# A change to a kernel

A Trainium2 kernel in Tile. Each change is traced through the code before it is run; then its result is given, and at the end why.

## The inputs

From the reference program:

~~~python
D_MODEL = 1024
BATCH = 1
SEQ = 256
DEPTH = 2
GRID_W = 64
CHUNK = 128
EPS = 1e-6
MIX_WIDTH = D_MODEL
RET_HEADS = 8
RET_DH = (MIX_WIDTH // 2) // RET_HEADS
RET_WIDTH = RET_HEADS * RET_DH
ROPE_BASE = 10000.0
NA_HEADS = 8
NA_DH = (MIX_WIDTH // 2) // NA_HEADS
NA_WIDTH = NA_HEADS * NA_DH
NA_WIN_R = 8
NA_WIN_C = 16
NA_QBLK = 16
AB_IN_DIM = 4 * RET_WIDTH + 3 * NA_WIDTH
SSD_INNER = 2 * D_MODEL
SSD_HEADDIM = 64
SSD_HEADS = SSD_INNER // SSD_HEADDIM
SSD_GROUPS = 4
SSD_HPG = SSD_HEADS // SSD_GROUPS
SSD_STATE = 128
SSD_CONV = 5
SSD_XBC = SSD_INNER + 2 * SSD_GROUPS * SSD_STATE
SSD_IN_DIM = SSD_INNER + SSD_XBC + 2 * SSD_HEADS
FFN_DIM = 2816
FFN_CONV = 3
N_EVEN = (DEPTH + 1) // 2
N_ODD = DEPTH // 2
DEPTH_2 = 1
HEAD_DIM = 64
MOBA_HEADS = 8
NSA_HEADS = 8
NSA_GROUPS = 2
NSA_HPG = NSA_HEADS // NSA_GROUPS
N_HEADS_TOTAL = MOBA_HEADS + NSA_HEADS
MOBA_WIDTH = MOBA_HEADS * HEAD_DIM
NSA_WIDTH = NSA_HEADS * HEAD_DIM
NSA_KV_WIDTH = NSA_GROUPS * HEAD_DIM
def setup_inputs(seed=0):
    out = dict(first_inputs(seed))
    for name, value in second_inputs(seed + 1).items():
        if name != "x":
            out[name + "_2"] = value
    return out
def setup_inputs(seed=0):
    import zlib
    import numpy as np
    out = dict(_drawn_inputs(seed))
    spreads = {}
    factors = {'c_conv_b': 3.436,
     'norm_w_2': 5.67,
     'q_norm_a_2': 8.0,
     'k_norm_a_2': 8.0,
     'q_norm_b_2': 8.0,
     'k_norm_cmp_2': 8.0,
     'k_norm_sel_2': 8.0,
     'k_norm_win_2': 8.0,
     'cmp_pos_k_2': 8.0,
     'cmp_w1_k_2': 4.325,
     'cmp_w2_k_2': 4.534,
     'cmp_pos_v_2': 8.0,
     'rel_bias_2': 3.754}
    for name, (base, spread) in spreads.items():
        noise = np.random.default_rng([zlib.crc32(name.encode()), seed]).standard_normal(out[name].shape)
        drawn = base * np.exp(spread * noise) if base else spread * noise
        out[name] = jnp.asarray(drawn.astype(out[name].dtype))
    for name, factor in factors.items():
        out[name] = (out[name] * factor).astype(out[name].dtype)
    return out
~~~

## The kernel

This version passes the check below. Parts that the changes do not touch are left out, as marked.

~~~python
import math
from contextlib import ExitStack
import numpy as np
import concourse.bass as bass
import concourse.tile as tile
from concourse import mybir
from concourse._compat import with_exitstack
import concourse._compat as _compat
def _warn_once_fixed(msg, *args, **kwargs):
    kwargs.pop("level", None)
_compat.warn_once_per_call_stack = _warn_once_fixed
_compat.log.warn_once_per_call_stack = _warn_once_fixed
try:
    import concourse.bass as _b
    _b.log.warn_once_per_call_stack = _warn_once_fixed
except Exception:
    pass
F32 = mybir.dt.float32
F32R = mybir.dt.float32r
BF = mybir.dt.bfloat16
AF = mybir.ActivationFunctionType
OP = mybir.AluOpType
AX = mybir.AxisListType
S = 256
D = 1024
FFN = 2816
EPS = 1e-6
NEG = -1e30
WU = 1072
AH = [200, 700]
TAGS = {"raw": 4, "whi": 5, "wlo": 5, "big": 18, "att": 12, "sq": 2, "xn": 2, "yc": 3, "pj": 3, "qtr": 6,
        "gain": 2, "sm": 16, "st": 12, "cw": 2}
PTAGS = {"acc": 2, "o": 2, "sc": 4}
class Program:
    LOOK = 64
    FUNCS = {"Exp": ("e",), "Tanh": ("e", "s", "g"), "Silu": ("s",), "Gelu_apprx_tanh": ("g",)}
    LAT = {"PE": 200, "DVE": 150, "ACT": 150, "POOL": 150, "DMA": 100}
    LAT_PE = 270
    LAT_SAME = {"PE": 0, "DVE": 130, "ACT": 140, "POOL": 60}
    def __init__(self, tc):
        self.tc, self.nc = tc, tc.nc
        self.ops, self.tiles, self.tags = [], {}, {}
        self.masks = {}
        self.shift, self.ahead = 0, AH[1]
    def pool(self, pool, tag, bufs):
        self.tags[tag] = {"pool": pool, "bufs": bufs, "queue": []}
    def tile(self, tag, shape, dtype, name):
        t = self.tags[tag]["pool"].tile(list(shape), dtype, name=name, tag=tag, bufs=self.tags[tag]["bufs"])
        pitch = 1
        for s in shape[1:]:
            pitch *= s
        self.tiles[t.tensor.name] = {"tag": tag, "pitch": pitch, "w": [], "r": [], "ops": [],
                                     "whole": t.space != bass.MemoryType.SB}
        self.tags[tag]["queue"].append(t.tensor.name)
        return t
    def region(self, ap):
        name = getattr(ap.tensor, "name", None)
        info = self.tiles.get(name)
        if info is None:
            return None
        if info["whole"]:
# ... lines 62 to 65 left out
        mask = self.masks.get(key)
        if mask is None:
            offs, run = [off], 1
            inner = dims[1:]
            if inner and inner[-1][0] == 1:
                run = inner[-1][1]
                inner = inner[:-1]
# ... lines 73 to 80 left out
    def add(self, eng, method, args, kw):
        aps = [a for a in list(args) + list(kw.values()) if isinstance(a, bass.AP)]
        out = kw["out"] if "out" in kw else args[0]
        outs = [out] + ([kw["accum_out"]] if kw.get("accum_out") is not None else [])
        ins = [a for a in aps if not any(a is o for o in outs)]
        if method == "matmul" and not kw.get("start", True):
            ins.append(out)
        i = len(self.ops)
        deps = set()
        reads = [r for r in map(self.region, ins) if r]
        writes = [r for r in map(self.region, outs) if r]
        for n, a, b, m in reads:
            for j, a2, b2, m2 in self.tiles[n]["w"]:
                if a < b2 and a2 < b and m & m2:
                    deps.add(j)
        for n, a, b, m in writes:
            t = self.tiles[n]
            for kind in ("w", "r"):
                keep = []
                for e in t[kind]:
                    j, a2, b2, m2 = e
                    if a < b2 and a2 < b and m & m2:
                        deps.add(j)
                        if a <= a2 and b2 <= b and not m2 & ~m:
                            continue
                    keep.append(e)
                t[kind] = keep
        deps.discard(i)
        names = {r[0] for r in reads + writes}
        for r in reads:
            self.tiles[r[0]]["r"].append((i,) + r[1:])
        for r in writes:
            self.tiles[r[0]]["w"].append((i,) + r[1:])
        for n in names:
            self.tiles[n]["ops"].append(i)
        e, cost, size, busy = self.price(eng, method, out, ins, kw, args)
        func = self.FUNCS.get(str(args[2]).split(".")[-1]) if method == "activation" else None
        self.ops.append({"eng": e, "call": (eng, method, args, kw), "deps": deps, "cost": cost, "size": size,
                         "busy": busy, "func": func, "tiles": names, "key": len(self.ops) + self.shift,
                         "ahead": self.ahead})
    def price(self, eng, method, out, ins, kw, args):
# ... lines 122 to 129 left out
        if eng == "PE":
# ... lines 131 to 135 left out
            return eng, passes * (max(c, out.shape[0] / 1.2) + 2.5), 0, passes * c
        ptr = sum(1 for a in ins if a.shape[-1] == 1 and len(a.shape) == 2 and n > 1)
        big = [a for a in ins if not (a.shape[-1] == 1 and len(a.shape) == 2)]
        psum = any(a.space == bass.MemoryType.PSUM for a in ins)
        if eng == "ACT":
            c = n / 1.2 + (51 if psum else 93) + 93 * ptr
            if kw.get("accum_out") is not None:
                c += 93
        elif eng == "DVE":
            nin = n
            for a in big:
# ... lines 147 to 149 left out
                nin = max(nin, k)
            fast = method in ("tensor_copy", "tensor_scalar", "memset") and not psum and len(big) <= 1
            c = nin / (1.92 if fast else 0.96) + 68 + 61 * (ptr > 0)
            if method == "reciprocal":
# ... lines 154 to 160 left out
    def run(ap):
        n = 1
        for st, k in reversed([tuple(x) for x in (ap.ap if ap.space == bass.MemoryType.DRAM else ap.ap[1:])]):
            if st != n and k > 1:
                break
            n *= k
        return n
# ... lines 168 to 176 left out
        def lat(a, b):
            if a == b:
                return self.LAT_SAME.get(a, 0)
            return self.LAT_PE if b == "PE" and a != "SP" else self.LAT[a]
# ... lines 181 to 198 left out
        def offer(i):
            for n in ops[i]["tiles"]:
                if n in alive:
                    continue
                tag = self.tiles[n]["tag"]
                if tile_pos[n] != tag_next[tag] or not tag_free[tag]:
                    parked[tag].setdefault(n, []).append(i)
                    return
            heapq.heappush(avail[ops[i]["eng"]], (prio[i], i))
        def unpark(tag):
            k = tag_next[tag]
            q = queues[tag]
            if k < len(q) and tag_free[tag] and q[k] in parked[tag]:
                for i in parked[tag].pop(q[k]):
                    offer(i)
        def tile_time(o, t):
            for n in o["tiles"]:
                if n not in alive:
                    f = tag_free[self.tiles[n]["tag"]]
                    t = max(t, min(f) if f else 0)
            return t
# ... lines 220 to 294 left out
    def pe_before(self, i):
        while i and self.ops[i]["eng"] != "PE":
            i -= 1
        return i
    def priority(self):
        return [o["key"] for o in self.ops]
    def emit(self):
        nc = self.nc
        eng = {"PE": nc.tensor, "ACT": nc.scalar, "DVE": nc.vector, "POOL": nc.gpsimd, "SP": nc.sync}
        order = self.schedule()
        with self.tc.manual_schedule():
            for i in order:
                e, method, args, kw = self.ops[i]["call"]
                getattr(eng[e], method)(*args, **kw)
class Engine:
    def __init__(self, prog, name):
        self.prog, self.name = prog, name
    def __getattr__(self, method):
        return lambda *a, **k: self.prog.add(self.name, method, a, k)
@with_exitstack
def build(ctx: ExitStack, tc: tile.TileContext, A: dict, out: bass.AP):
    P = Program(tc)
    PE, ACT, DVE, POOL, SP = (Engine(P, n) for n in ("PE", "ACT", "DVE", "POOL", "SP"))
    SB, PS, DR = bass.MemoryType.SB, bass.MemoryType.PSUM, bass.MemoryType.DRAM
    sbuf = ctx.enter_context(tc.tile_pool(name="sbuf", bufs=1))
    psum = ctx.enter_context(tc.tile_pool(name="psum", bufs=1, space=PS))
    dram = ctx.enter_context(tc.tile_pool(name="dram", bufs=1, space=DR))
# ... lines 322 to 325 left out
    def one(shape, name, dtype=F32, pool=None):
        P.pool(pool or sbuf, name, 1)
        return P.tile(name, shape, dtype, name)
    def big(name, shape=(128, 1024), dtype=F32):
        return P.tile("big", shape, dtype, name)
    def half(name, shape=(128, 512), dtype=F32, tag="att"):
        return P.tile(tag, shape, dtype, name)
    def quarter(name, shape=(128, 256), dtype=F32):
        return P.tile("qtr", shape, dtype, name)
    def small(name, n, p=128, tag="sm"):
        return P.tile(tag, (p, n), F32, name)
    def bank(tag, name):
        return P.tile(tag, (128, 512), F32, name)
    def brow(ap, n):
        return bass.AP(tensor=ap.tensor, offset=ap.offset, ap=[[0, 128], [1, n]])
    xt = [one((128, D), f"xt{i}") for i in range(2)]
    xin = A["x"].rearrange("b (t p) d -> p (b t) d", p=128)
    for tt in range(2):
        SP.dma_start(xt[tt], xin[:, tt])
    ident = one((128, 128), "ident")
    SP.dma_start(ident, A["c_ident"])
    mhalf = one((128, 8), "mhalf")
    DVE.memset(mhalf, -0.5)
    share = [0.0, 0.0]
    def load_w(w, k0, nk, c0, n):
        per = max(1, WU // n)
        parts = []
        for a in range(0, nk, per):
            b = min(nk, a + per)
            sz = (b - a) * n
            raw = P.tile("raw", (128, WU), F32, "raw")[:, :sz]
            SP.dma_start(raw.rearrange("p (k n) -> p k n", n=n),
                         w[(k0 + a) * 128:(k0 + b) * 128, c0:c0 + n].rearrange("(k p) n -> p k n", p=128))
            hv = P.tile("whi", (128, WU), F32R, "whi")[:, :sz]
            lv = P.tile("wlo", (128, WU), F32R, "wlo")[:, :sz]
            ACT.activation(hv, raw, AF.Copy)
            share[0] += share[1]
            (POOL if share[0] >= 1 else DVE).tensor_tensor(lv, raw, hv.bitcast(F32), op=OP.subtract)
# ... lines 364 to 366 left out
            for k in range(b - a):
                parts.append((hv[:, k, :], lv[:, k, :]))
        return parts
    def mm3(ps, sh, sl, mh, ml, start, stop):
        PE.matmul(ps, sh, mh, start=start, stop=False)
        PE.matmul(ps, sh, ml, start=False, stop=False)
        PE.matmul(ps, sl, mh, start=False, stop=stop)
    class Split:
        def __init__(self, name, nk):
            self.h, self.l = [], []
            for k in range(0, nk, 4):
                n = min(4, nk - k)
                self.h.append(big(f"{name}h{k}", (128, n, S), F32R))
                self.l.append(big(f"{name}l{k}", (128, n, S), F32R))
        def __call__(self, k):
            return self.h[k // 4][:, k % 4, :], self.l[k // 4][:, k % 4, :]
        def four(self, k, ts):
            return self.h[k // 4][:, :, ts], self.l[k // 4][:, :, ts]
    def split_to(ps, hl):
        ACT.activation(hl[0], ps, AF.Copy)
        DVE.tensor_tensor(hl[1], ps, hl[0].bitcast(F32), op=OP.subtract)
    def transpose4(src, tag="sc"):
        ps = bank(tag, "tps").rearrange("p (k t) -> p k t", k=4)
        for k in range(4):
            PE.transpose(ps[:, k, :], src[:, k * 128:(k + 1) * 128], ident)
        return ps
    def tsl(tt):
        return slice(tt * 128, (tt + 1) * 128)
    def proj_a(hT, w, c0, n, consumer, k_tiles=8, lead=False):
        ps = [bank("acc", "pa"), bank("acc", "pa")]
        if lead:
            parts = load_w(w, 0, k_tiles, c0, n)
            for tt in range(2):
                for k in range(k_tiles):
                    h, lo = hT(k)
                    mm3(ps[tt][:, :n], h[:, tsl(tt)], lo[:, tsl(tt)], parts[k][0], parts[k][1],
                        k == 0, k == k_tiles - 1)
            for tt in range(2):
                consumer(tt, ps[tt][:, :n])
            return
        hk = k_tiles // 2
        for k0 in (0, hk):
            parts = load_w(w, k0, hk, c0, n)
            if k0 == 0:
                order = [(i, tt) for i in range(hk) for tt in range(2)]
            else:
                order = [(i, tt) for tt in range(2) for i in range(hk)]
            for i, tt in order:
                h, lo = hT(k0 + i)
                mm3(ps[tt][:, :n], h[:, tsl(tt)], lo[:, tsl(tt)], parts[i][0], parts[i][1],
                    k0 + i == 0, k0 + i == k_tiles - 1)
        for tt in range(2):
            consumer(tt, ps[tt][:, :n])
    def proj_b(hT, w, c0, consumer, tag="acc"):
        ps = bank(tag, "pb").rearrange("p (b t) -> p b t", b=2)
        parts = load_w(w, 0, 8, c0, 256)
        for b in range(2):
            cs = slice(b * 128, (b + 1) * 128)
            for k in range(8):
                h, lo = hT(k)
                mm3(ps[:, b, :], parts[k][0][:, cs], parts[k][1][:, cs], h, lo, k == 0, k == 7)
        consumer(ps)
    def rstd_of(ss, n, scale, eps):
        v = small("rv", n)
        DVE.tensor_scalar(v, ss, scale, eps, op0=OP.mult, op1=OP.add)
        return power(v, n)
    def power(v, n, p=128):
        r = small("rs", n, p)
        POOL.tensor_tensor(r, v, mhalf[:p, :n], op=OP.pow)
        return r
    def gain(ap, name):
        g = P.tile("gain", (128, D), F32, name)
        SP.dma_start(g, brow(ap, D))
        return g
    def rstd_model(parts):
        ss, v = small("ss", 2), small("rv", 1)
        for i, p in enumerate(parts):
            sq = half("sq", tag="sq")
            ACT.activation(sq, p, AF.Square, scale=1.0 / 32, accum_out=ss[:, i:i + 1])
        DVE.scalar_tensor_tensor(v, ss[:, 0:1], EPS, ss[:, 1:2], op0=OP.add, op1=OP.add)
        return power(v, 1)
    def halves(t):
        return [t[:, nh * 512:(nh + 1) * 512] for nh in range(2)]
    def prenorm(hT, g, tt):
        r = rstd_model(halves(xt[tt]))
        for nh in range(2):
            xn = half("xn", tag="xn")
            DVE.scalar_tensor_tensor(xn, halves(xt[tt])[nh], r, halves(g)[nh], op0=OP.mult, op1=OP.mult)
            split_to(transpose4(xn), hT.four(nh * 4, tsl(tt)))
    def postnorm(ps, g, tt):
        r = rstd_model(ps)
        for nh in range(2):
            t = half("xn", tag="xn")
            xs = halves(xt[tt])[nh]
            DVE.scalar_tensor_tensor(t, ps[nh], r, halves(g)[nh], op0=OP.mult, op1=OP.mult)
            (POOL if nh == 0 else DVE).tensor_tensor(xs, xs, t, op=OP.add)
    def between(po, gp, gn, name):
        hT = Split(name, 8)
        for tt in range(2):
            if po is not None:
                postnorm(po.ps[tt], gp, tt)
            prenorm(hT, gn, tt)
        return hT
    class OutProj:
        def __init__(self, src, w, n):
            a, b = [bank("acc", "po") for _ in range(2)], [bank("o", "po") for _ in range(2)]
            self.ps = [[a[tt], b[tt]] for tt in range(2)]
            self.src, self.w = src, w
            self.left = {nh: n for nh in range(2)}
            self.begun = set()
        def seg(self, ks, nhs, last=False):
            ws = {nh: load_w(self.w, ks[0], len(ks), nh * 512, 512) for nh in nhs}
            if last:
                order = [(tt, nh, i) for tt in range(2) for nh in nhs for i in range(len(ks))]
            else:
                order = [(tt, nh, i) for nh in nhs for i in range(len(ks)) for tt in range(2)]
            for nh in nhs:
                self.left[nh] -= len(ks)
            for tt, nh, i in order:
                h, lo = self.src(ks[i])
                mm3(self.ps[tt][nh], h[:, tsl(tt)], lo[:, tsl(tt)], ws[nh][i][0], ws[nh][i][1],
                    (tt, nh) not in self.begun, self.left[nh] == 0 and i == len(ks) - 1)
                self.begun.add((tt, nh))
    def softplus_into(dst, x, p, n):
# ... lines 491 to 503 left out
    def layer0():
# ... lines 505 to 518 left out
        def evac_b(dst, scale, i):
            return lambda ps: ACT.activation(dst[:, 2 * i:2 * i + 2, :], ps, AF.Copy, scale=scale)
        proj_a(hT, w, 3072, 512, lambda tt, ps: ACT.activation(nv[:, tt], ps, AF.Copy), lead=True)
        for i in range(2):
            proj_b(hT, w, 2048 + i * 256, evac_b(nqT, 0.125, i))
        for i in range(2):
            proj_b(hT, w, 2560 + i * 256, evac_b(nkT, 1.0, i))
        rpb = A["ab_na_rpb"]
        P.ahead = AH[0]
        skew = [one((64, 7, 128), f"nask{h}", pool=dram) for h in range(8)]
        for h in range(8):
            SP.dma_start(skew[h][:, :, 0:127],
                         bass.AP(tensor=rpb.tensor, offset=rpb.offset + h * 465 + 4 * 31 - 48,
                                 ap=[[0, 64], [31, 7], [1, 127]]))
        P.ahead = AH[1]
        no = [bank("o", "no") for _ in range(2)]
        sums = [small("nsum", 8, tag="st") for _ in range(2)]
        nmx = [small("nmx", 8, tag="st") for _ in range(2)]
        for h in range(8):
            bt = half("nab", (128, 6, 64), tag="yc")
            for qr in range(2):
                SP.dma_start(bt[64 * qr:64 * qr + 64],
                             bass.AP(tensor=skew[h].tensor, offset=skew[h].offset + 63 + (1 - qr) * 128,
                                     ap=[[895, 64], [128, 6], [1, 64]]))
            POOL.tensor_tensor(bt, bt, namask[:, None, :].to_broadcast([128, 6, 64]), op=OP.add)
            b, p0 = h // 2, 64 * (h % 2)
            sp = bank("sc", "ns").rearrange("p (q t) -> p q t", q=2)
            for qt in range(2):
                PE.matmul(sp[:, qt, :], nqT[p0:p0 + 64, b, tsl(qt)], nkT[p0:p0 + 64, b, :], start=True, stop=True)
            s_ = half("nss", (128, 2, S))
            for qt in range(2):
                DVE.tensor_tensor_reduce(s_[:, qt], sp[:, qt],
                                         bt[:, 2 - 2 * qt:6 - 2 * qt, :].rearrange("p r c -> p (r c)"),
                                         -1.0, 3e38, OP.add, OP.min, accum_out=nmx[qt][:, h:h + 1])
            for qt in range(2):
                ACT.activation(s_[:, qt], s_[:, qt], AF.Exp, bias=nmx[qt][:, h:h + 1], scale=-1.0,
                               accum_out=sums[qt][:, h:h + 1])
            tp = bank("sc", "nt").rearrange("p (k q t) -> p k q t", k=2, q=2)
            for qt in range(2):
                for kt in range(2):
                    PE.transpose(tp[:, kt, qt, :], s_[:, qt, tsl(kt)], ident)
            pt = half("npt", (128, 2, 2, 128))
            ACT.activation(pt, tp, AF.Copy)
            for qt in range(2):
                for kt in range(2):
                    PE.matmul(no[qt][:, h * 64:(h + 1) * 64], pt[:, kt, qt, :], nv[:, kt, h * 64:(h + 1) * 64],
                              start=kt == 0, stop=kt == 1)
        for qt in range(2):
            rs = small("nrs", 8)
            DVE.reciprocal(rs, sums[qt])
            on = half("on", (128, 8, 64), tag="yc")
            DVE.tensor_tensor(on, no[qt].rearrange("p (h d) -> p h d", h=8),
                              rs[:, :, None].to_broadcast([128, 8, 64]), op=OP.mult)
            split_to(transpose4(on.rearrange("p h d -> p (h d)")), cat.four(4, tsl(qt)))
        DVE.tensor_scalar(nl, lgt, -1.0, None, op0=OP.mult)
        softplus_into(lg, nl, 128, 16)
        DVE.tensor_scalar(lg, lg, -1.0, None, op0=OP.mult)
        def rot(dst, scale, i):
            def f(ps):
                xs, t2 = half("xs", (128, 2, S), tag="pj"), half("t2", (128, 2, S), tag="pj")
                ACT.activation(xs, ps, AF.Copy, scale=scale)
                for p in range(0, 128, 32):
                    ACT.activation(t2[p ^ 32:(p ^ 32) + 32], ps[p:p + 32], AF.Copy, scale=scale)
                DVE.tensor_tensor(t2, t2, sinT[:, None, :].to_broadcast([128, 2, S]), op=OP.mult)
                DVE.tensor_tensor(xs, xs, cosT[:, None, :].to_broadcast([128, 2, S]), op=OP.mult)
                DVE.tensor_tensor(dst[:, 2 * i:2 * i + 2, :], xs, t2, op=OP.add)
            return f
        for i in range(2):
            proj_b(hT, w, i * 256, rot(qT, 1.0, i))
        for i in range(2):
            proj_b(hT, w, 512 + i * 256, rot(kT, 0.125, i))
        proj_a(hT, w, 1024, 512, lambda tt, ps: ACT.activation(rv[:, tt], ps, AF.Copy))
        yps = [bank("o", "ry") for _ in range(2)]
        for h in range(8):
            ex = half("ex", (128, 384))
# ... lines 594 to 596 left out
            b, p0 = h // 2, 64 * (h % 2)
            sp = bank("sc", "rs").rearrange("p (l t) -> p l t", l=2)
            for i, lt in enumerate((1, 0)):
                PE.matmul(sp[:, i, :], kT[p0:p0 + 64, b, tsl(lt)], qT[p0:p0 + 64, b, :], start=True, stop=True)
            m = half("rm", (128, 2, S))
            exw = bass.AP(tensor=ex.tensor, offset=ex.offset, ap=[list(ex.ap[0]), [128, 2], [1, S]])
            DVE.tensor_tensor(m, sp, exw, op=OP.mult)
            for jt in range(2):
                for i, lt in enumerate((1, 0)):
                    PE.matmul(yps[jt][:, h * 64:(h + 1) * 64], m[:, i, tsl(jt)], rv[:, lt, h * 64:(h + 1) * 64],
                              start=i == 0, stop=i == 1)
        def rg_evac(tt, ps):
            th = half("th", tag="pj")
            ACT.activation(th, ps, AF.Tanh, scale=0.5)
            DVE.scalar_tensor_tensor(gg[:, tt], th, 1.0, ps, op0=OP.add, op1=OP.mult)
            DVE.tensor_tensor(gg[:, tt], gg[:, tt], gn, op=OP.mult)
        proj_a(hT, w, 1536, 512, rg_evac)
        po = OutProj(cat, A["ab_w_out"], 8)
        po.seg([4, 5, 6, 7], [0])
        for jt in range(2):
            y3 = yps[jt].rearrange("p (h d) -> p h d", h=8)
# ... lines 618 to 633 left out
        po.seg([0, 1, 2, 3], [0, 1], last=True)
        return po, gain(A["norm_mix_post"][0:1], "gpost")
    def ffn(l, po, gpo):
        cwb = P.tile("cw", (128, 4, 44), F32, "cwb")
# ... lines 638 to 642 left out
        def conv(ps, blk, name):
            c = quarter(name)
            ACT.activation(c, ps, AF.Identity, bias=cwb[:, 3, blk:blk + 1], scale=cwb[:, 1, blk:blk + 1])
            DVE.scalar_tensor_tensor(c[:, 1:], ps[:, :S - 1], cwb[:, 0, blk:blk + 1], c[:, 1:],
                                     op0=OP.mult, op1=OP.add)
            DVE.scalar_tensor_tensor(c[:, :S - 1], ps[:, 1:], cwb[:, 2, blk:blk + 1], c[:, :S - 1],
                                     op0=OP.mult, op1=OP.add)
            return c
        def gate(i, ps):
            for b in range(2):
                c = conv(ps[:, b], 2 * i + b, f"cg{b}")
                ACT.activation(c, c, AF.Gelu_apprx_tanh)
                gt.append(c)
        def val(i, ps):
            for b in range(2):
                blk = 2 * i + b
                c = conv(ps[:, b], 22 + blk, "cv")
                DVE.tensor_tensor(c, gt.pop(0), c, op=OP.mult)
                split_to(c, u(blk))
        gt = []
        tp = [bank("sc", "gt").rearrange("p (b t) -> p b t", b=2) for _ in range(2)]
        def turn(tt, ps):
            t = half("gtk", tag="att")
            ACT.activation(t, ps, AF.Copy)
            for k in range(4):
                PE.transpose(tp[k // 2][:, k % 2, tsl(tt)], t[:, tsl(k)], ident)
        proj_a(hT, w, 0, 512, turn, lead=True)
# ... lines 670 to 675 left out
        po = OutProj(u, A["ffn_w_down"][l], 22)
        for k in range(0, 18, 2):
            po.seg([k, k + 1], [0, 1])
        po.seg([18, 19, 20, 21], [0, 1], last=True)
        return po, gain(A["norm_ffn_post"][l:l + 1], "gpost")
    def layer1(po, gpo):
# ... lines 682 to 689 left out
        cwb = P.tile("cw", (128, 6, 24), F32, "cwb")
# ... lines 691 to 698 left out
        for gq in range(4):
# ... lines 700 to 702 left out
        xs, zz, yT = {}, {}, {}
        def in_z(gq, lead=False):
            zz[gq] = big(f"zz{gq}", (128, 2, 8, 64))
            zg = zz[gq].rearrange("p t h d -> p t (h d)")
            def fz(tt, ps):
                th = half("th", tag="pj")
                ACT.activation(th, ps, AF.Tanh, scale=0.5)
                DVE.scalar_tensor_tensor(zg[:, tt], th, 1.0, ps, op0=OP.add, op1=OP.mult)
            proj_a(hT, w, gq * 512, 512, fz, lead=lead)
# ... lines 712 to 724 left out
        for tt in range(2):
            tp = bank("sc", "dtp").rearrange("p (a b) -> p a b", b=64)
            for a in range(2):
                PE.transpose(tp[:, a, :], dta[:, a, tsl(tt)], ident[:64, :64])
            ACT.activation(dtt[:, tt], tp[:, 0:2], AF.Copy)
        cps = bank("sc", "cs")
        for dr in range(2):
            for ch in range(2):
# ... lines 733 to 747 left out
        SP.dma_start(prow.rearrange("a h d c t -> (a h) (d c t)"), pv[0:96])
        bps = bank("sc", "bd").rearrange("p (a b) -> p a b", b=32)
        PE.matmul(bps[:, 0, :], tri[:, 0, :], dtt[:, 1, 1, 0:32], start=True, stop=True)
        PE.matmul(bps[:, 1, :], tri[:, 1, :], dtt[:, 0, 1, 32:64], start=True, stop=True)
# ... lines 752 to 757 left out
        def conv5(ps, blk, dst):
            c = quarter("cx")
            ACT.activation(c, ps, AF.Identity, bias=cwb[:, 5, blk:blk + 1], scale=cwb[:, 2, blk:blk + 1])
            for t in (0, 1, 3, 4):
                d_ = t - 2
                o0, o1 = max(0, -d_), S - max(0, d_)
                DVE.scalar_tensor_tensor(c[:, o0:o1], ps[:, o0 + d_:o1 + d_], cwb[:, t, blk:blk + 1],
                                         c[:, o0:o1], op0=OP.mult, op1=OP.add)
            ACT.activation(dst, c, AF.Silu)
        def bc_block(i):
            def f(ps):
                for b in range(2):
                    j = 2 * i + b
                    conv5(ps[:, b], 16 + j, (bT if j < 4 else cT)[:, j % 4])
            return f
        for i in range(4):
            proj_b(hT, w, 4096 + i * 256, bc_block(i), tag=("acc", "sc")[i % 2])
        def in_x(gq):
            xs[gq] = big(f"xs{gq}", (128, 2, 8, 64))
            xg = xs[gq].rearrange("p t h d -> p t (h d)")
            for i in range(2):
                def f(ps):
                    xc = half("xc", (128, 2, S), tag="pj")
                    for b in range(2):
                        conv5(ps[:, b], 4 * gq + 2 * i + b, xc[:, b])
                    tp = bank("sc", "xt").rearrange("p (t b c) -> p t b c", t=2, b=2)
                    for tt in range(2):
                        for b in range(2):
                            PE.transpose(tp[:, tt, b, :], xc[:, b, tsl(tt)], ident)
                    ACT.activation(xg[:, :, i * 256:(i + 1) * 256].rearrange("p t (b c) -> p t b c", b=2), tp, AF.Copy)
                proj_b(hT, w, 2048 + gq * 512 + i * 256, f, tag=("acc", "sc")[i % 2])
        def bc(ap):
            return ap[:, :, None].to_broadcast([128, 8, 64])
        XENG = (POOL, POOL)
        def ssd_group(gq):
            hs = slice(gq * 8, gq * 8 + 8)
            x_, z_ = xs[gq], zz[gq]
            ng = half("ng")
            SP.dma_start(ng, brow(A["c_norm_g"][:, gq * 512:(gq + 1) * 512], 512))
            cbp = bank("sc", "cb").rearrange("p (l t) -> p l t", l=2)
            for lt in range(2):
                PE.matmul(cbp[:, lt, :], bT[:, gq, tsl(lt)], cT[:, gq, :], start=True, stop=True)
            cbm = half("cbm", (128, 2, 2, 128))
            cbo = quarter("cbo", (128, 2, 128))
            for lt in range(2):
                DVE.tensor_tensor(cbm[:, lt], cbp[:, lt, tsl(lt)][:, None, :].to_broadcast([128, 2, 128]),
                                  tri[:, 0:3:2, :], op=OP.mult)
                ACT.activation(cbo[:, lt], cbp[:, lt, tsl(1 - lt)], AF.Copy)
            xto = []
            for tt in range(2):
                t = half(f"xt{tt}", (128, 8, 64))
                POOL.tensor_tensor(t, x_[:, tt], bc(bd[:, 2 + tt, hs]), op=OP.mult)
                xto.append(t)
            yT[gq] = Split(f"yT{gq}", 4)
            for c in range(2):
                mv = big("mv", (99, 2, 8, 128), BF)
                for i in range(2):
                    SP.dma_start(mv[0:96, i], dm[:, gq])
                    SP.dma_start(mv[96:99, i], prow[:, hs, i, c, :])
                xfb = []
                for dr in range(2):
                    t = half(f"x{dr}", (128, 8, 64))
                    XENG[dr].tensor_tensor(t, x_[:, c], bc(dtt[:, c, 0, dr * 32 + gq * 8:dr * 32 + gq * 8 + 8]), op=OP.mult)
                    xfb.append(t)
                yp = bank("o", "sy")
                for q in range(2):
                    es = []
                    for dr in range(2):
                        tps = bank("sc", "tfb")
                        PE.matmul(tps, pst[:, dr, tsl(c)], mv[:, dr, q * 4:q * 4 + 4, :], start=True, stop=True)
                        e = half("e", (128, 4, 128))
                        ef = e.rearrange("p h j -> p (h j)")
                        ACT.activation(ef, tps, AF.Relu, scale=-1.0)
                        ACT.activation(ef, ef, AF.Exp, scale=-1.0)
                        DVE.tensor_tensor(e, e, cbm[:, c, dr][:, None, :].to_broadcast([128, 4, 128]), op=OP.mult)
                        es.append(e)
                    for hh in range(4):
                        h = q * 4 + hh
                        for dr in range(2):
                            PE.matmul(yp[:, h * 64:(h + 1) * 64], es[dr][:, hh], xfb[dr][:, h],
                                      start=dr == 0, stop=dr == 1)
                of = bank("sc", "of")
                PE.matmul(of, cbo[:, 1 - c], xto[1 - c].rearrange("p h d -> p (h d)"), start=True, stop=True)
                t1 = half("t1", (128, 8, 64), tag="yc")
                POOL.tensor_tensor(t1, x_[:, c], bc(dsk[:, hs]), op=OP.mult)
                t2 = half("t2", (128, 8, 64), tag="xn")
                DVE.tensor_tensor(t2, of.rearrange("p (h d) -> p h d", h=8), bc(bd[:, 1 - c, hs]), op=OP.mult)
                DVE.tensor_tensor(t1, t1, t2, op=OP.add)
                DVE.tensor_tensor(t1, yp.rearrange("p (h d) -> p h d", h=8), t1, op=OP.add)
                DVE.tensor_tensor(t1, t1, z_[:, c], op=OP.mult)
                t1f = t1.rearrange("p h d -> p (h d)")
                ss = small("sss", 1)
                sq = half("sq", tag="sq")
                ACT.activation(sq, t1f, AF.Square, accum_out=ss)
                r = rstd_of(ss, 1, 1.0 / 512, 4 * EPS)
                DVE.scalar_tensor_tensor(t1f, t1f, r, ng, op0=OP.mult, op1=OP.mult)
                split_to(transpose4(t1f), yT[gq].four(0, tsl(c)))
        for gq in range(4):
            in_x(gq)
        share[1] = 0.0
        in_z(1)
        ssd_group(0)
        in_z(2)
        ssd_group(1)
        in_z(3)
        ssd_group(2)
        po = OutProj(lambda k: yT[k // 4](k % 4), A["c_w_out"], 16)
        for k in range(0, 12, 4):
            po.seg(list(range(k, k + 4)), [0])
        ssd_group(3)
        for k in range(0, 12, 4):
            po.seg(list(range(k, k + 4)), [1])
        po.seg([12, 13, 14, 15], [0, 1], last=True)
        return po, gain(A["norm_mix_post"][1:2], "gpost")
    def bias_rows():
        rb, oneh, negrow = half("rb", (32, 16)), half("oneh", (32, 384)), half("negr", (16, 384))
        POOL.dma_start(rb, A["rel_bias_2"])
        POOL.dma_start(oneh, A["c_oneh"])
        POOL.dma_start(negrow, A["c_negrow"])
        bp = bank("sc", "bp")
        PE.matmul(bp[:16, :384], rb, oneh, start=True, stop=True)
        br = half("br", (16, 384))
        DVE.tensor_tensor(br, bp[:16, :384], negrow, op=OP.add)
# ... lines 881 to 886 left out
    def block2(bsk, po, gpo):
        w = A["w_in_2"]
        hT = between(po, gpo, gain(A["norm_w_2"], "gpre"), "b")
        k2 = big("k2")
        cut = iter(np.cumsum([0, 6, 4, 64, 128, 128, 8, 60, 48, 64, 256, 16, 16, 128]).tolist())
        a0 = next(cut)
        def piece():
            nonlocal a0
            a1 = next(cut)
            v = k2[:, a0:a1]
            a0 = a1
            return v
# ... lines 899 to 910 left out
        DVE.tensor_scalar(gk[:, 1:4], nrm[:, 3:6], nrm[:, 2:3], 0.125, op0=OP.mult, op1=OP.mult)
        def normT(dst, sc):
            def f(tt, ps):
                p3 = ps.rearrange("p (h d) -> p h d", h=8)
                sq = half("sq", (128, 8, 64), tag="pj")
                ACT.activation(sq, p3, AF.Square)
                s2 = small("hs2", 8)
                DVE.tensor_reduce(s2, sq, axis=AX.X, op=OP.add)
                r = rstd_of(s2, 8, 1.0 / 64, EPS)
                kn = half("kn", (128, 8, 64), tag="pj")
                DVE.tensor_tensor(kn, p3, r[:, :, None].to_broadcast([128, 8, 64]), op=OP.mult)
                tp = transpose4(kn.rearrange("p h d -> p (h d)"))
                ACT.activation(dst[:, :, tsl(tt)], tp, AF.Copy, scale=1.0 if sc is None else sc)
            return f
        def attn(q, kfun, vfun, bias0, name):
            o = [bank("o", name) for _ in range(2)]
            sums = [small(f"asum{t}", 8, tag="st") for t in range(2)]
            nmx = [small(f"amx{t}", 8, tag="st") for t in range(2)]
            for h in range(8):
                b, p0 = h // 2, 64 * (h % 2)
                bt = quarter("bias")
                SP.dma_start(bt, bass.AP(tensor=bsk.tensor, offset=bsk.offset + (bias0 + h) * 128 * 384 + 127,
                                         ap=[[383, 128], [1, S]]))
                sp = bank("sc", "as")
                kk = kfun(h)
                PE.matmul(sp[:, 0:128], q[p0:p0 + 64, b, 0:128], kk[:, 0:128], start=True, stop=True)
                PE.matmul(sp[:, 128:384], q[p0:p0 + 64, b, 128:256], kk, start=True, stop=True)
                s_ = half("ass", (128, 384))
                cols = (slice(0, 128), slice(128, 384))
                for qt in range(2):
                    DVE.tensor_tensor_reduce(s_[:, cols[qt]], sp[:, cols[qt]], bt[:, 128 * (1 - qt):], -1.0, 3e38,
                                             OP.add, OP.min, accum_out=nmx[qt][:, h:h + 1])
                for qt in range(2):
                    ACT.activation(s_[:, cols[qt]], s_[:, cols[qt]], AF.Exp, bias=nmx[qt][:, h:h + 1], scale=-1.0,
                                   accum_out=sums[qt][:, h:h + 1])
                tp = bank("sc", "at")
                for i in range(3):
                    PE.transpose(tp[:, tsl(i)], s_[:, tsl(i)], ident)
                pt = half("apt", (128, 384))
                ACT.activation(pt, tp[:, :384], AF.Copy)
                hs = slice(h * 64, (h + 1) * 64)
                PE.matmul(o[0][:, hs], pt[:, 0:128], vfun(0, h), start=True, stop=True)
                PE.matmul(o[1][:, hs], pt[:, 128:256], vfun(0, h), start=True, stop=False)
                PE.matmul(o[1][:, hs], pt[:, 256:384], vfun(1, h), start=False, stop=True)
            return o, sums
        qa, ka = big("qa", (128, 4, S)), big("ka", (128, 4, S))
        va = big("va", (128, 2, 512))
        proj_a(hT, w, 0, 512, normT(qa, None), lead=True)
        proj_a(hT, w, 512, 512, normT(ka, gk[:, 0:1]))
        proj_a(hT, w, 1024, 512, lambda tt, ps: ACT.activation(va[:, tt], ps, AF.Copy))
        ksw = big("ksw", (128, 2, 2, S))
        vv = big("vv")
        vsw = vv[:, 0:512].rearrange("p (t s d) -> p t s d", t=2, s=2)
        vbd = vv[:, 512:1024].rearrange("p (h d) -> p h d", h=8)
        qb = big("qb", (128, 4, S))
        def swkv(tt, ps):
            p4 = ps.rearrange("p (s v g d) -> p s v g d", s=2, v=2, g=2)
# ... lines 968 to 973 left out
            kn = half("kn", (128, 2, 2, 2, 64), tag="pj")
            for s_ in range(2):
                DVE.tensor_tensor(kn[:, s_], kp[:, s_][:, :, None, :].to_broadcast([128, 2, 2, 64]),
                                  r[:, 2 * s_:2 * s_ + 2][:, :, None, None].to_broadcast([128, 2, 2, 64]), op=OP.mult)
            ACT.activation(vsw[:, tt].rearrange("p s (g d) -> p s g d", g=2), p4[:, :, 1], AF.Copy)
            tp = transpose4(kn.rearrange("p s g c d -> p (s g c d)")).rearrange("p (s g) t -> p s g t", s=2)
            for s_ in range(2):
                ACT.activation(ksw[:, s_, :, tsl(tt)], tp[:, s_], AF.Copy, scale=gk[:, 2 + s_:3 + s_])
        oa, asums = attn(qa, lambda h: ka[64 * (h % 2):64 * (h % 2) + 64, h // 2, :],
                         lambda kt, h: va[:, kt, h * 64:(h + 1) * 64], 0, "oa")
        proj_a(hT, w, 2816, 512, swkv)
        proj_a(hT, w, 2048, 512, normT(qb, None))
        ya = big("ya", (128, 2, 512))
        for tt in range(2):
# ... lines 988 to 992 left out
        def kcvc(ps):
            for par in range(2):
                for gq in range(2):
                    gs = slice(64 * gq, 64 * gq + 64)
                    src = ps[gs, :, par:]
                    src = bass.AP(tensor=src.tensor, offset=src.offset, ap=[list(src.ap[0]), [S, 2], [2, 16], [16, 15]])
                    DVE.tensor_tensor(st[64 * par:64 * par + 64, :, :, gq * 15:(gq + 1) * 15], src,
                                      pos[gs, par, :, :, None].to_broadcast([64, 2, 16, 15]), op=OP.add)
        proj_b(hT, w, 2560, kcvc)
        for kv in range(2):
            w1 = A["cmp_w1_k_2" if kv == 0 else "cmp_w1_v_2"]
            cb_ = bank("sc", "ch")
            hp, hq, cp, t2 = cb_[:, 0:S], cb_[:, 256:316].rearrange("p (i c) -> p i c", i=2), cb_[:, 320:384], cb_[:, 384:448]
            for part in range(4):
                raw = P.tile("raw", (128, WU), F32, "raw")[:, :1024].rearrange("p (k n) -> p k n", k=4)
                SP.dma_start(raw, w1[part * 512:(part + 1) * 512].rearrange("(k p) n -> p k n", p=128))
                for k in range(4):
                    s_ = part * 4 + k
                    PE.matmul(hp[:30, :S], st[:, kv, s_, :], raw[:, k, :], start=s_ == 0, stop=s_ == 15)
            h1 = quarter("h1", (30, S))
# ... lines 1013 to 1042 left out
        def zgate(dst, ps, lo, n):
            th = half("th", tag="pj")
            ACT.activation(th[:, :n], ps, AF.Tanh, scale=0.5)
            DVE.scalar_tensor_tensor(dst[:, lo:lo + n], th[:, :n], 1.0, ps, op0=OP.add, op1=OP.mult)
        def gb0(tt, ps):
            ACT.activation(gb[:, tt].rearrange("p h c -> p (h c)"), ps[:, :24], AF.Tanh, scale=0.5)
            zgate(zb[:, tt], ps[:, 24:268], 0, 244)
# ... lines 1050 to 1052 left out
        def coef(tt, br_, sm):
            rs = small("crs", 8)
            DVE.reciprocal(rs, sm)
            DVE.scalar_tensor_tensor(rs, gb[:, tt, :, br_], 1.0, rs, op0=OP.add, op1=OP.mult)
            DVE.tensor_scalar(rs, rs, 0.5, None, op0=OP.mult)
            return rs[:, :, None].to_broadcast([128, 8, 64])
        def swa(s_):
            return attn(qb, lambda h: ksw[64 * (h % 2):64 * (h % 2) + 64, s_, h // 4, :],
                        lambda kt, h: vsw[:, kt, s_, (h // 4) * 64:(h // 4) * 64 + 64], 8, f"os{s_}")
        def swa_out(s_, o, sm):
            for tt in range(2):
                o3 = o[tt].rearrange("p (h d) -> p h d", h=8)
                if s_ == 0:
                    DVE.tensor_tensor(ob[:, tt], o3, coef(tt, 1, sm[tt]), op=OP.mult)
                else:
                    t = half("ot", (128, 8, 64), tag="yc")
                    DVE.tensor_tensor(t, o3, coef(tt, 2, sm[tt]), op=OP.mult)
                    DVE.tensor_tensor(ob[:, tt], ob[:, tt], t, op=OP.add)
# ... lines 1071 to 1104 left out
        for tt in range(2):
# ... lines 1106 to 1113 left out
            def fa(tt, ps):
                t = mg[tt] = half("mga")
                DVE.scalar_tensor_tensor(t, gms[0, nh][:, tt], 1.0, ps, op0=OP.add, op1=OP.mult)
            def fb(tt, ps):
                t = half("mgb", tag="yc")
                DVE.scalar_tensor_tensor(t, gms[1, nh][:, tt], 1.0, ps, op0=OP.add, op1=OP.mult)
                DVE.tensor_tensor(t, t, mg[tt], op=OP.add)
                split_to(transpose4(t), mT.four(nh * 4, tsl(tt)))
            proj_a(yaT, A["w_branch_a_2"], nh * 512, 512, fa, k_tiles=4)
            proj_a(ybT, A["w_branch_b_2"], nh * 512, 512, fb, k_tiles=4)
        po = OutProj(mT, A["w_out_2"], 8)
        for k in (0, 2, 4):
            po.seg([k, k + 1], [0, 1])
        po.seg([6, 7], [0, 1], last=True)
        ov = out.rearrange("b (t p) d -> p (b t) d", p=128)
        for tt in range(2):
# ... lines 1130 to 1145 left out
    half = 32
# ... lines 1147 to 1189 left out
def _arrange(inputs):
# ... lines 1191 to 1210 left out
    o["nrm6"] = np.tile(np.stack([a[n][0] for n in names], axis=1), (2, 1))
    pos = np.stack([a["cmp_pos_k_2"][0], a["cmp_pos_v_2"][0]])
    o["cmp_pos"] = np.tile(pos.reshape(2, 16, 2, 64).transpose(3, 2, 0, 1), (2, 1, 1, 1))
# ... lines 1214 to 1217 left out
def kernel(**inputs):
# ... lines 1219 to 1223 left out
    for name, a in _arrange(inputs).items():
        arrays[f"in_{name}"] = a
        aps[name] = nc.dram_tensor(f"in_{name}", a.shape, mybir.dt.from_np(a.dtype), kind="ExternalInput").ap()
    out = nc.dram_tensor("out_0_dram", (1, S, D), F32, kind="ExternalOutput").ap()
# ... lines 1228 to 1232 left out
~~~

## The check

Each version is built for the chip and then run in the instruction-level simulator with its race detector on. The run must end, and the outputs must be finite and agree with the reference within bounds. A version can fail by a data race, a semaphore race, a deadlock, NaN or inf, wrong values, a read of memory that it has not written, or a refusal by the build. The simulator fills memory that was never written with NaN and refuses most reads of bytes that still belong to an earlier tile. Tile gives a tile its slot at its first write; tiles of one tag take their slots in the order in which the code first writes them, while other ready work may be reordered; a deadlock over slots is found when the kernel is built. The race detector takes semaphore waits and drains, with what follows from them, as order. Queue order serves between TensorE's matmuls and transposes, except in the row-tile case below; on another engine it does not order a compute instruction's write after an earlier compute instruction's read, whatever the distance. It also counts as data races, when nothing orders them, two engines on one PSUM bank and 32-partition quadrant, reads included; two matmuls from different row tiles of one tiling mode into one bank and quadrant; and two Pool instructions in which different Q7 cores both read or both write the same 16 partitions, the cores being counted from each operand's start partition. A wait on an engine's compute instruction covers its earlier compute instructions. Most reads of SBUF or PSUM bytes last written under another tensor's name are refused, padding included.

## Change 1, to the kernel above

~~~diff
--- before.py
+++ after.py
@@ -28,6 +28,7 @@
 NEG = -1e30
 WU = 1072
 AH = [200, 700]
+DEPTH = [1, 1, 1, 1]
 TAGS = {"raw": 4, "whi": 5, "wlo": 5, "big": 18, "att": 12, "sq": 2, "xn": 2, "yc": 3, "pj": 3, "qtr": 6,
         "gain": 2, "sm": 16, "st": 12, "cw": 2}
 PTAGS = {"acc": 2, "o": 2, "sc": 4}
@@ -90,9 +91,12 @@
         reads = [r for r in map(self.region, ins) if r]
         writes = [r for r in map(self.region, outs) if r]
         for n, a, b, m in reads:
+            got = 0
             for j, a2, b2, m2 in self.tiles[n]["w"]:
                 if a < b2 and a2 < b and m & m2:
                     deps.add(j)
+                    got |= m2
+            assert not m & ~got, f"{n} is read before it is written"
         for n, a, b, m in writes:
             t = self.tiles[n]
             for kind in ("w", "r"):
@@ -392,6 +396,12 @@
         return ps
     def tsl(tt):
         return slice(tt * 128, (tt + 1) * 128)
+    def staged(first, second, n, depth):
+        for i in range(n + depth):
+            if i < n:
+                first(i)
+            if i >= depth:
+                second(i - depth)
     def proj_a(hT, w, c0, n, consumer, k_tiles=8, lead=False):
         ps = [bank("acc", "pa"), bank("acc", "pa")]
         if lead:
@@ -534,7 +544,8 @@
         no = [bank("o", "no") for _ in range(2)]
         sums = [small("nsum", 8, tag="st") for _ in range(2)]
         nmx = [small("nmx", 8, tag="st") for _ in range(2)]
-        for h in range(8):
+        ns = {}
+        def na_score(h):
             bt = half("nab", (128, 6, 64), tag="yc")
             for qr in range(2):
                 SP.dma_start(bt[64 * qr:64 * qr + 64],
@@ -545,7 +556,7 @@
             sp = bank("sc", "ns").rearrange("p (q t) -> p q t", q=2)
             for qt in range(2):
                 PE.matmul(sp[:, qt, :], nqT[p0:p0 + 64, b, tsl(qt)], nkT[p0:p0 + 64, b, :], start=True, stop=True)
-            s_ = half("nss", (128, 2, S))
+            s_ = ns[h] = half("nss", (128, 2, S))
             for qt in range(2):
                 DVE.tensor_tensor_reduce(s_[:, qt], sp[:, qt],
                                          bt[:, 2 - 2 * qt:6 - 2 * qt, :].rearrange("p r c -> p (r c)"),
@@ -553,6 +564,8 @@
             for qt in range(2):
                 ACT.activation(s_[:, qt], s_[:, qt], AF.Exp, bias=nmx[qt][:, h:h + 1], scale=-1.0,
                                accum_out=sums[qt][:, h:h + 1])
+        def na_sum(h):
+            s_ = ns.pop(h)
             tp = bank("sc", "nt").rearrange("p (k q t) -> p k q t", k=2, q=2)
             for qt in range(2):
                 for kt in range(2):
@@ -563,6 +576,7 @@
                 for kt in range(2):
                     PE.matmul(no[qt][:, h * 64:(h + 1) * 64], pt[:, kt, qt, :], nv[:, kt, h * 64:(h + 1) * 64],
                               start=kt == 0, stop=kt == 1)
+        staged(na_score, na_sum, 8, DEPTH[0])
         for qt in range(2):
             rs = small("nrs", 8)
             DVE.reciprocal(rs, sums[qt])
@@ -772,24 +786,32 @@
             return f
         for i in range(4):
             proj_b(hT, w, 4096 + i * 256, bc_block(i), tag=("acc", "sc")[i % 2])
+        waiting = []
+        def late(depth, f=None):
+            if f is not None:
+                waiting.append(f)
+            while len(waiting) > depth:
+                waiting.pop(0)()
         def in_x(gq):
             xs[gq] = big(f"xs{gq}", (128, 2, 8, 64))
             xg = xs[gq].rearrange("p t h d -> p t (h d)")
+            def turn(i, xc):
+                tp = bank("sc", "xt").rearrange("p (t b c) -> p t b c", t=2, b=2)
+                for tt in range(2):
+                    for b in range(2):
+                        PE.transpose(tp[:, tt, b, :], xc[:, b, tsl(tt)], ident)
+                ACT.activation(xg[:, :, i * 256:(i + 1) * 256].rearrange("p t (b c) -> p t b c", b=2), tp, AF.Copy)
             for i in range(2):
-                def f(ps):
+                def f(ps, i=i):
                     xc = half("xc", (128, 2, S), tag="pj")
                     for b in range(2):
                         conv5(ps[:, b], 4 * gq + 2 * i + b, xc[:, b])
-                    tp = bank("sc", "xt").rearrange("p (t b c) -> p t b c", t=2, b=2)
-                    for tt in range(2):
-                        for b in range(2):
-                            PE.transpose(tp[:, tt, b, :], xc[:, b, tsl(tt)], ident)
-                    ACT.activation(xg[:, :, i * 256:(i + 1) * 256].rearrange("p t (b c) -> p t b c", b=2), tp, AF.Copy)
+                    late(DEPTH[3], lambda: turn(i, xc))
                 proj_b(hT, w, 2048 + gq * 512 + i * 256, f, tag=("acc", "sc")[i % 2])
         def bc(ap):
             return ap[:, :, None].to_broadcast([128, 8, 64])
         XENG = (POOL, POOL)
-        def ssd_group(gq):
+        def ssd_group(gq, then=None):
             hs = slice(gq * 8, gq * 8 + 8)
             x_, z_ = xs[gq], zz[gq]
             ng = half("ng")
@@ -809,7 +831,7 @@
                 POOL.tensor_tensor(t, x_[:, tt], bc(bd[:, 2 + tt, hs]), op=OP.mult)
                 xto.append(t)
             yT[gq] = Split(f"yT{gq}", 4)
-            for c in range(2):
+            def head(c):
                 mv = big("mv", (99, 2, 8, 128), BF)
                 for i in range(2):
                     SP.dma_start(mv[0:96, i], dm[:, gq])
@@ -844,6 +866,9 @@
                 DVE.tensor_tensor(t2, of.rearrange("p (h d) -> p h d", h=8), bc(bd[:, 1 - c, hs]), op=OP.mult)
                 DVE.tensor_tensor(t1, t1, t2, op=OP.add)
                 DVE.tensor_tensor(t1, yp.rearrange("p (h d) -> p h d", h=8), t1, op=OP.add)
+                t1s[c] = t1
+            def tail(c):
+                t1 = t1s.pop(c)
                 DVE.tensor_tensor(t1, t1, z_[:, c], op=OP.mult)
                 t1f = t1.rearrange("p h d -> p (h d)")
                 ss = small("sss", 1)
@@ -852,8 +877,15 @@
                 r = rstd_of(ss, 1, 1.0 / 512, 4 * EPS)
                 DVE.scalar_tensor_tensor(t1f, t1f, r, ng, op0=OP.mult, op1=OP.mult)
                 split_to(transpose4(t1f), yT[gq].four(0, tsl(c)))
+            t1s = {}
+            for c in range(2):
+                head(c)
+                late(DEPTH[2], lambda c=c: tail(c))
+                if c == 0 and then:
+                    then()
         for gq in range(4):
             in_x(gq)
+        late(0)
         share[1] = 0.0
         in_z(1)
         ssd_group(0)
@@ -862,9 +894,10 @@
         in_z(3)
         ssd_group(2)
         po = OutProj(lambda k: yT[k // 4](k % 4), A["c_w_out"], 16)
-        for k in range(0, 12, 4):
+        for k in (0, 4):
             po.seg(list(range(k, k + 4)), [0])
-        ssd_group(3)
+        ssd_group(3, lambda: po.seg([8, 9, 10, 11], [0]))
+        late(0)
         for k in range(0, 12, 4):
             po.seg(list(range(k, k + 4)), [1])
         po.seg([12, 13, 14, 15], [0, 1], last=True)
@@ -926,7 +959,8 @@
             o = [bank("o", name) for _ in range(2)]
             sums = [small(f"asum{t}", 8, tag="st") for t in range(2)]
             nmx = [small(f"amx{t}", 8, tag="st") for t in range(2)]
-            for h in range(8):
+            ss = {}
+            def score(h):
                 b, p0 = h // 2, 64 * (h % 2)
                 bt = quarter("bias")
                 SP.dma_start(bt, bass.AP(tensor=bsk.tensor, offset=bsk.offset + (bias0 + h) * 128 * 384 + 127,
@@ -935,7 +969,7 @@
                 kk = kfun(h)
                 PE.matmul(sp[:, 0:128], q[p0:p0 + 64, b, 0:128], kk[:, 0:128], start=True, stop=True)
                 PE.matmul(sp[:, 128:384], q[p0:p0 + 64, b, 128:256], kk, start=True, stop=True)
-                s_ = half("ass", (128, 384))
+                s_ = ss[h] = half("ass", (128, 384))
                 cols = (slice(0, 128), slice(128, 384))
                 for qt in range(2):
                     DVE.tensor_tensor_reduce(s_[:, cols[qt]], sp[:, cols[qt]], bt[:, 128 * (1 - qt):], -1.0, 3e38,
@@ -943,6 +977,8 @@
                 for qt in range(2):
                     ACT.activation(s_[:, cols[qt]], s_[:, cols[qt]], AF.Exp, bias=nmx[qt][:, h:h + 1], scale=-1.0,
                                    accum_out=sums[qt][:, h:h + 1])
+            def wsum(h):
+                s_ = ss.pop(h)
                 tp = bank("sc", "at")
                 for i in range(3):
                     PE.transpose(tp[:, tsl(i)], s_[:, tsl(i)], ident)
@@ -952,6 +988,7 @@
                 PE.matmul(o[0][:, hs], pt[:, 0:128], vfun(0, h), start=True, stop=True)
                 PE.matmul(o[1][:, hs], pt[:, 128:256], vfun(0, h), start=True, stop=False)
                 PE.matmul(o[1][:, hs], pt[:, 256:384], vfun(1, h), start=False, stop=True)
+            staged(score, wsum, 8, DEPTH[1])
             return o, sums
         qa, ka = big("qa", (128, 4, S)), big("ka", (128, 4, S))
         va = big("va", (128, 2, 512))
~~~

### Trace

**Step 1, the hunks.**
- `DEPTH = [1, 1, 1, 1]`: a module constant.
- `Program.add`: builds `got` from overlapping write masks and asserts that each read is covered.
- `staged`: emits `first` ahead of `second` by `depth`.
- Neighbourhood attention: split into `na_score` and `na_sum`, with `ns[h]` between. Tags `yc`, `sc`, `att`, `st`; banks `no`.
- `late`, and `turn` inside `in_x`: the transposes of `xc` (tag `pj`) are delayed. Banks `sc`, tile `xs`.
- `ssd_group`: `head(c)` and `tail(c)`, with `t1s[c]` (tag `yc`), `ng` (tag `att`), `zz` and `yT` (tag `big`).
- Calls: `late(0)` twice, and the third `po.seg` of column half 0 is passed as `then`.
- `attn`: `score` and `wsum`, with `ss[h]`; tags `qtr`, `att`, `sc`, banks `o`.

**Step 2, the assert.** Can it refuse a legitimate read? For a whole-tile entry (`"whole": t.space != bass.MemoryType.SB`), PSUM and DRAM, the mask is set up in left-out lines; the name suggests that any write covers any read. For SBUF, `got |= m2` unites every overlapping write. A write is dropped from the list only when `a <= a2 and b2 <= b and not m2 & ~m`, so a wider one replaces it and coverage never shrinks. An in-place operand is the same object as `out` and is filtered by `not any(a is o for o in outs)`. A matmul with `start=False` appends `out`, which the `start=True` matmul before it wrote. Printed partial reads fit: `bt[:, 128 * (1 - qt):]` follows a DMA of all 256 columns; `mv` receives partitions 0–95 and 96–98 before its matmul. The exact mask code in `region` is partly left out, so a small doubt remains there; no printed read is uncovered.

**Step 3, neighbourhood attention.** With n=8 and depth=1, `staged` runs i=0: score 0; i=1: score 1, sum 0; i=4: score 4, sum 3; i=8: sum 7. `ns.pop(h)` finds its key each time. Live `att` tiles are two `nss` and one `npt`, one more than before, out of 12. `sc` order is ns0, ns1, nt0, ns2, nt1; each bank is drained by DVE or ACT without needing a later bank, so four slots suffice. `yc` holds `nab`, consumed within the score. Could two accumulation groups in `no[qt]` interleave? Only `na_sum` writes it, kt=0 then kt=1, and in `add` the write-on-write test makes each matmul depend on the previous writer of that tile. The Trainium skill's PSUM page warns that a second open group's starting matmul clears the bank's bits; here no second group opens before the first finishes. `sums` and `nmx` are read after all eight heads, after `staged` returns.

**Step 4, `attn`.** The same trip order gives score 0, score 1, wsum 0, …, wsum 7. `ss.pop(h)` matches `ss[h]`. `o[1]` takes its start and stop matmuls consecutively. `bias` is used up in `score`; six `qtr` slots are ample. The local `ss` dictionary belongs to `attn`, so no other `ss` is disturbed. `p0`, `b` and `cols` are needed only by `score`; `wsum` uses `hs`, which it defines itself.

**Step 5, `in_x`.** Does a late closure see the wrong index? `f(ps, i=i)` binds i at definition, and the lambda captures that call's `i` and `xc`; `turn` captures its own `xg`. Trips: gq=0,i=0 queues turn(0); gq=0,i=1 writes xc1, then runs turn(0); gq=1,i=0 writes a third xc, then runs the second turn. At most two `xc` are live of three `pj` slots. Is `xs[3]` complete before `ssd_group`? `late(0)` stands directly after the loop and empties the list, so `x_` is written before its first read, and the `th` tiles of `in_z(1)` meet no held `xc`.

**Step 6, `head` and `tail`.** `t1s = {}` precedes the loop. Order: head g0c0; head g0c1, tail g0c0; in_z(2); head g1c0, tail g0c1; head g1c1, tail g1c0; and so on. Every tail closes over its own call's `z_`, `ng`, `gq` and `t1s`. Two `t1` are live out of three `yc`; `t2` on `xn` ends inside `head`.

`att`: while group 1's head 0 runs, ng0, ng1, cbm, xt0, xt1, x0, x1 and two `e` make nine live of 12.

**Step 7, `big` slots.** Can the longer life of `zz` block 18 slots? In first-write order, counting `bT`, `cT` as two (their creation is left out): head g1c0 has hT 4, xs 3, zz0–2 3, bT/cT 2, yT0 2, mv 1 = 15. When zz3 is first written: hT 4, xs 2, zz1–3 3, bT/cT 2, yT0–1 4 = 15. The former code reached 16 in group 1 (hT 4, xs 3, zz 2, bT/cT 2, yT 4, mv 1), since `yT` was written before the second `mv`. The delay of `yT` to the tail lowers that, so the new peak does not exceed the old one, whatever other `big` tiles persist.

**Step 8, the output projection.** Is `yT[2]` complete when `then` reads k=8..11? After `ssd_group(2)` only tail g2c1 waits. In `ssd_group(3)`, head 0 is followed by `late(DEPTH[2], …)`, which runs tail g2c1, and only then comes `then()`. Segments 0 and 4 need yT[0] and yT[1]; tail g1c1 ran inside group 2. The next `late(0)` runs tail g3c1 before `[12, 13, 14, 15]`. `left[0]` goes 16, 12, 8, 4, 0, and `begun` gives one start per bank.

**Step 9, the `o` banks.** `OutProj` creates two `o` tiles before group 3 asks for `sy`, and there are two slots. Would `sy` wait behind them for ever? A slot is given at first write; the nh=1 banks are first written in the `[1]` segments, after both heads of group 3 and the final `late(0)`. The two `sy` go first and are released by DVE. `then` writes only nh=0, the `acc` banks, which no head or tail uses. The list that `tile_pos` is filled from is in left-out lines of `schedule`; the relative order of these first writes is unaltered by the diff.

**Step 10, ordering on the chip.** No engine of an instruction changes, no operand shape changes, and no semaphore is written by hand. The moved operations still pass through `add`, and Tile generates the waits, so DVE, ACT and PE meeting on a PSUM bank remain ordered. Pool operands keep their partitions.

**Step 11, weighing.** No fault was followed to a failure. The riskiest new access is `then`'s read of `yT[2]`, closed by `late(DEPTH[2], lambda c=c: tail(c))` running before `then()`. Residual doubt lies in the assert against unseen mask code and in slots behind unseen allocations. The forecast is that the version will pass.

Verdict before the run: it passes the check (chance of passing: 87 in 100).

### Result

The version passed the check.

## Why change 1 passed

A near version read memory that it had not written, or went out of bounds:

~~~text
RuntimeError: Attempt to read data for sbuf tensor yT2h0_1027 (id: 807) accessed memory that's potentially conflicting with
  - sh0_670 (line 49, id: 519)
~~~

From that version to this one:

~~~diff
--- before.py
+++ after.py
@@ -92,7 +92,10 @@
         writes = [r for r in map(self.region, outs) if r]
         for n, a, b, m in reads:
+            got = 0
             for j, a2, b2, m2 in self.tiles[n]["w"]:
                 if a < b2 and a2 < b and m & m2:
                     deps.add(j)
+                    got |= m2
+            assert not m & ~got, f"{n} is read before it is written"
         for n, a, b, m in writes:
             t = self.tiles[n]
@@ -809,5 +812,5 @@
             return ap[:, :, None].to_broadcast([128, 8, 64])
         XENG = (POOL, POOL)
-        def ssd_group(gq):
+        def ssd_group(gq, then=None):
             hs = slice(gq * 8, gq * 8 + 8)
             x_, z_ = xs[gq], zz[gq]
@@ -879,4 +882,6 @@
                 head(c)
                 late(DEPTH[2], lambda c=c: tail(c))
+                if c == 0 and then:
+                    then()
         for gq in range(4):
             in_x(gq)
@@ -890,7 +895,7 @@
         ssd_group(2)
         po = OutProj(lambda k: yT[k // 4](k % 4), A["c_w_out"], 16)
-        for k in range(0, 12, 4):
+        for k in (0, 4):
             po.seg(list(range(k, k + 4)), [0])
-        ssd_group(3)
+        ssd_group(3, lambda: po.seg([8, 9, 10, 11], [0]))
         late(0)
         for k in range(0, 12, 4):
~~~

The easiest break is the deferred `tail`. After `ssd_group(2)` its second tail, the writer of `yT[2].four(0, tsl(1))`, still sits in `waiting`, because `late(DEPTH[2], ...)` keeps one entry.

The near version ran `for k in range(0, 12, 4)` for column half 0 before `ssd_group(3)`. The k = 8 segment therefore recorded matmuls on `yT[2]`, both `tsl(tt)`, while the writes of tokens 128–255 were not yet recorded. `add` draws a dependency only to writers already listed, so nothing made those reads wait. The message says that a read of `yT2h0_1027` met bytes still marked as `sh0_670`. That reading is the tt = 1 half, likely; the message names the tiles, not the matmul. `sh0` is likely a `Split` tile of the layer's `hT`, whose slot was reused (creation left out).

Here `for k in (0, 4)` stays ahead, and `[8, 9, 10, 11]` goes in as `then`. Inside group 3, `late(DEPTH[2], lambda c=c: tail(c))` at c = 0 pops the group 2 tail before `then()`. The last tail is flushed by `late(0)` ahead of `[12, 13, 14, 15]`. The deciding rule, that a read must be recorded after its write, comes from the code of `add`; the refusal comes from the message. The new assert would likely stop the near order at record time (not run).

The trace in hindsight. The forecast was right. Step 8 decided it: tail of group 2, chunk 1, runs before `then()`, and `left[0]` recounts as 16, 12, 8, 4, 0.

Step 2 is false in "An in-place operand is the same object as `out` and is filtered": `ACT.activation(s_[:, qt], s_[:, qt], ...)` makes two slice objects, so the input stays in `ins`; an earlier write covers it, so the assert still holds. Step 3 is false in "`sums` and `nmx` are read after all eight heads": `na_score` itself reads `nmx` as the `bias` of its Exp, after the reduce that writes it; only `sums` is read after `staged` returns. The order inside `na_score` is unchanged, so nothing fails by it.

Step 7's sums recount (15, 15, 16), but its peak claim checks only two new moments and takes `bT`, `cT` as two unseen tiles. Steps 2 and 9 rested partly on left-out `region` and `schedule`. The pass settles the doubts about the assert and slots for this build; it settles nothing about a chip.

To carry over. When work is deferred through a queue and dependencies are recorded in program order, check for each consumer that the deferred writer has been popped before the consumer is recorded, especially at the boundary between the last producer group and its first reader.
